# A change to a kernel

A Trainium2 kernel in raw Bass. Each change is traced through the code before it is run; then its result is given, and at the end why.

## The inputs

From the reference program:

~~~python
D_MODEL = 1024
BATCH = 1
SEQ = 1024
DEPTH = 1
GLA_HEADS = 4
GLA_DV = D_MODEL // GLA_HEADS
GLA_DK = GLA_DV // 2
GLA_RANK = 16
GLA_TAU = 16.0
GLA_CHUNK = 64
SWA_HD = 64
SWA_HEADS = D_MODEL // SWA_HD
SWA_KV_HEADS = 2
SWA_WINDOW = 128
ROPE_DIM = SWA_HD // 4
ROPE_THETA = 500000.0
D_FF = 2816
CONV_W = 3
N_BRANCH = 2
LN_EPS = 1e-5
RMS_EPS = 1e-6
ALPHA = (2.0 * DEPTH) ** 0.25
BETA = (8.0 * DEPTH) ** -0.25
N_MOD = 6
SPLITS = (
    GLA_HEADS * GLA_DK,
    GLA_HEADS * GLA_DK,
    GLA_HEADS * GLA_DV,
    GLA_HEADS * GLA_DV,
    GLA_RANK,
    SWA_HEADS * SWA_HD,
    SWA_KV_HEADS * SWA_HD,
    SWA_KV_HEADS * SWA_HD,
    N_BRANCH * D_MODEL,
)
D_IN = sum(SPLITS)
SPLIT_POINTS = tuple(int(v) for v in np.cumsum(SPLITS)[:-1])
_first_inputs = first_inputs
_narrow_inputs = first_inputs
DEPTH_2 = 2
GRID_W = 64
CTX_LEN = 256
N_EVEN = (DEPTH_2 + 1) // 2
N_ODD = DEPTH_2 // 2
NORM_EPS = 1e-6
ROPE_BASE = 10000.0
RET_HEADS = 8
RET_HD = 64
RWKV_HEADS = 8
def setup_inputs(seed=0):
    out = dict(first_inputs(seed))
    for name, value in second_inputs(seed + 1).items():
        if name != "x":
            out[name + "_2"] = value
    return out
def setup_inputs(seed=0):
    import zlib
    import numpy as np
    out = dict(_drawn_inputs(seed))
    spreads = {}
    factors = {}
    for name, (base, spread) in spreads.items():
        noise = np.random.default_rng([zlib.crc32(name.encode()), seed]).standard_normal(out[name].shape)
        drawn = base * np.exp(spread * noise) if base else spread * noise
        out[name] = __import__('jax').numpy.asarray(drawn.astype(out[name].dtype))
    for name, factor in factors.items():
        out[name] = (out[name] * factor).astype(out[name].dtype)
    return out
~~~

## The kernel

This version passes the check below. Parts that the changes do not touch are left out, as marked.

~~~python
import math
from collections import namedtuple
from contextlib import ExitStack, contextmanager
import numpy as np
import concourse.bass as bass
from concourse import mybir
F32 = mybir.dt.float32
I32 = mybir.dt.int32
U32 = mybir.dt.uint32
F32R = mybir.dt.float32r
ALU = mybir.AluOpType
ACT = mybir.ActivationFunctionType
AX_X = mybir.AxisListType.X
P = 128
D = 1024
KC = D // P
SEQ = 1024
NT = SEQ // P
CTX = 256
NTC = CTX // P
ALL = CTX + SEQ
NTA = ALL // P
# ... lines 23 to 25 left out
DMA = 16
@contextmanager
def stage(nc, name, *signals):
    sems = {s: nc.alloc_semaphore(f"{name}_{s}") for s in signals}
    with ExitStack() as mem:
        def sb(label, shape, dt=F32):
            return mem.enter_context(nc.sbuf_tensor(f"{name}_{label}", shape, dt))
        def ps(label, shape=(P, 512), dt=F32):
            return mem.enter_context(nc.psum_tensor(f"{name}_{label}", list(shape), dt))
        with nc.Block() as block:
            yield block, namedtuple("Signals", signals)(**sems), sb, ps
    nc.clear_and_free_semaphores(list(sems.values()))
    nc.all_engine_barrier()
def rows(start, n=P):
    return bass.ds(start, n)
def col_view(vec):
    return vec.rearrange("(k p) -> p k", p=P)
def ada_stage(nc, jobs):
    W = 512
    for n, (cs, w, b, out) in enumerate(jobs):
        M, N = len(cs), w.shape[1]
# ... lines 47 to 50 left out
            bias = sb("bias", [M, N])
# ... lines 52 to 107 left out
def gemm_stage(nc, name, hi, lo, kc, ntiles, w, out, width=512):
    N = w.shape[1]
# ... lines 110 to 117 left out
    half = ntiles // 2
# ... lines 119 to 127 left out
        def strips(eng, body, behind=None):
# ... lines 129 to 150 left out
            def load(st, par, col, wd):
                if not isinstance(st, int) or st >= 2:
                    if split:
                        sp.wait_ge(s.lo_done, st - 1)
                    else:
                        sp.wait_ge(s.mm, (st - 1) * ntiles)
                sp.dma_start(w_buf[:, par, :, :wd], w_v[:, :, bass.ds(col, wd)]).then_inc((s.w_even, s.w_odd)[par], DMA)
# ... lines 158 to 177 left out
            def body(st, par, col, wd):
                if not isinstance(st, int) or st >= 2:
                    eng.wait_ge(s.out_even if par == 0 else s.out_odd, (st - par) * (DMA // 2))
                for t in range(which, ntiles, 2):
                    bank = (par * ntiles + t) % nb
                    eng.wait_ge(s.mm, st * ntiles + t + 1)
                    if which == 0:
                        op = eng.activation(o_buf[:, par, t, :wd], acc[bank][:, :wd], ACT.Copy)
                    else:
                        op = eng.tensor_copy(o_buf[:, par, t, :wd], acc[bank][:, :wd])
                    op.then_inc(free, 1)
# ... lines 189 to 232 left out
    stored = (s.g_out0, s.g_out1, s.g_out2, s.g_out3)
    w_v = w.rearrange("(k p) n -> p k n", p=P)
    chunks, units = len(strips) * KC, len(plan)
    first = [min(u for u in range(units) if plan[u].strip == st) for st in range(len(strips))] + [units]
# ... lines 237 to 239 left out
    def load(eng, c):
        if c < chunks:
            col, wd = strips[c // KC]
            if c >= RAW:
                eng.wait_ge(s.g_lo, c - RAW + 1)
            eng.dma_start(raw[:, c % RAW, :wd], w_v[:, c % KC, col:col + wd]).then_inc(raw_in[c % RAW], DMA)
# ... lines 246 to 261 left out
        wd, bank, tt = strips[st][1], acc[u % 2], slice(tok, tok + P)
# ... lines 263 to 291 left out
    def all_landed(eng, upto=units):
# ... lines 293 to 296 left out
def norm_stage(nc, name, ident, src, row0, ntiles, hT, tok0, norm=None, scale=None, shift=None, weight=None,
               res=None, gate=None, alpha=1.0, affine=None, keep=None, final=None, res_row0=0):
    eps2 = 1e-5 if norm == "ln" else 1e-6
    with stage(nc, name, "rows_in", "x_even", "x_odd", "r_even", "r_odd", "gated", "x_free", "chain", "xn", "turned", "ps_free", "var", "std", "kept_even", "kept_odd", "cols") as (block, s, sb, ps):
# ... lines 301 to 303 left out
        g_row = sb("g_row", [P, D]) if affine else None
# ... lines 305 to 317 left out
        def _(act):
# ... lines 319 to 330 left out
            with act.Fori(0, ntiles // 2) as i:
                for par in range(2):
# ... lines 333 to 335 left out
                    if norm and final is None:
                        act.wait_ge(s.turned, 2 * i + par + 1)
                        for k in range(KC):
                            bank = 2 * par + k // 4
                            op = act.activation(hT[:, k, bass.ds(i * (2 * P) + (tok0 + par * P), P)],
                                                acc[bank][:, (k % 4) * P:(k % 4 + 1) * P], ACT.Identity,
                                                scale=cols[:, 0, k:k + 1], bias=cols[:, 1, k:k + 1])
# ... lines 343 to 379 left out
        def _(pe):
            if norm and final is None:
                pe.sem_inc(s.ps_free, 2)
                with pe.Fori(0, ntiles // 2) as i:
                    for par in range(2):
                        pe.wait_ge(s.xn, 2 * i + par + 1)
                        pe.wait_ge(s.ps_free, 2 * i + par + 1)
                        for k in range(KC):
                            bank = 2 * par + k // 4
# ... lines 389 to 450 left out
C_Q, C_K, C_V, C_R, C_LR, C_QB, C_GA, C_GB = 0, 512, 1024, 2048, 3072, 3088, 4368, 5392
GH, GDK, GDV, CH = 4, 128, 256, 64
# ... lines 453 to 455 left out
def project_stage(nc, name, ident, parts, w, tiles, kinds, hi=None, lo=None, gates=None, alpha=1.0, affine=None, norm="rms", final=None):
# ... lines 457 to 462 left out
    with stage(nc, name, "const", "cols", "w_even", "w_odd", "w_hi", "w_lo", "x_even", "x_odd", "silu", "gated", "turned", "y_hi", "y_lo", "mm", "r_out", "r_free",
# ... lines 464 to 474 left out
        g_row = sb("g_row", [P, D]) if affine else None
# ... lines 476 to 492 left out
        def in_order(step):
            step("turn", 0)
            for t in range(n + 1):
                if t + 1 < n:
                    step("turn", t + 1)
                if t:
                    step("norm", t - 1)
                if t < n:
                    step("mult", t)
                if t:
                    step("back", t - 1)
# ... lines 504 to 590 left out
        def _(act):
# ... lines 592 to 601 left out
            def silu(t):
# ... lines 603 to 608 left out
            def step(what, t):
                if what == "turn":
                    for hf in range(2):
# ... lines 612 to 614 left out
                        act.activation(y_hi[:, t % 2, hf * 4:hf * 4 + 4], by_chunk(pt[hf]), ACT.Copy).then_inc(s.y_hi, 1)
# ... lines 616 to 618 left out
                if what == "norm":
                    for q in range(n_norms):
                        act.wait_ge(s.var, t * n_norms + q + 1)
                        act.activation(rstd[:, 0:1], rstd[:, 1:2], ACT.Sqrt).then_inc(s.std, 1)
                if what == "mult":
                    silu(t + 2)
                    for hf in range(2):
# ... lines 626 to 628 left out
                        act.activation(r[:, hf * 512:(hf + 1) * 512], acc[t % 2][hf][:], ACT.Copy).then_inc(s.r_out, 1)
                if what == "back" and hi is not None:
# ... lines 631 to 636 left out
                    for k in range(KC):
                        act.activation(h[:, k, :], pb[k // 4][:, (k % 4) * P:(k % 4 + 1) * P], ACT.Identity,
                                       scale=cols[:, m, 0, k:k + 1], bias=cols[:, m, 1, k:k + 1])
                    act.drain()
                    act.sem_inc(s.h, 1)
                    act.activation(hi[:, :, rows(tiles[t].row)], h[:], ACT.Copy).then_inc(s.h_hi, 1)
# ... lines 643 to 646 left out
        def _(dve):
            def gated(t):
                if gates and t < n:
                    dve.wait_ge(s.silu, t + 1)
                    dve.tensor_tensor(x[:, t % 2], x[:, t % 2], z[:, t % 2], ALU.mult).then_inc(s.gated, 1)
            def weights(k):
                dve.wait_ge(s.w_hi, k + 1)
                dve.tensor_tensor(w_lo[:, k], raw[:, k % 2], w_hi[:, k], ALU.subtract).then_inc(s.w_lo, 1)
# ... lines 655 to 664 left out
            def norm_of(src_t, dst_t, kind, eps, nth):
# ... lines 666 to 670 left out
                if kind == "rms":
                    dve.scalar_tensor_tensor(rstd[:, 1:2], mv[:, 0:1], mv[:, 0:1], mv[:, 1:2], ALU.mult, ALU.add)
                    dve.drain()
                    dve.tensor_scalar(rstd[:, 1:2], rstd[:, 1:2], eps, None, ALU.add).then_inc(s.var, 1)
                else:
                    dve.tensor_scalar(rstd[:, 1:2], mv[:, 1:2], eps, None, ALU.add).then_inc(s.var, 1)
                dve.wait_ge(s.std, nth + 1)
# ... lines 678 to 684 left out
            def step(what, t):
                if what == "turn":
                    for hf in range(2):
                        dve.wait_ge(s.y_hi, 2 * t + hf + 1)
                        dve.tensor_tensor(y_lo[:, t % 2, hf * 4:hf * 4 + 4], by_chunk(pt[hf]), y_hi[:, t % 2, hf * 4:hf * 4 + 4], ALU.subtract).then_inc(s.y_lo, 1)
# ... lines 690 to 693 left out
                if what == "mult":
                    gated(t + 2)
                if what == "norm":
# ... lines 697 to 702 left out
                    if affine:
                        norm_of(xt, xt, "ln", 1e-5, t * n_norms)
                        dve.tensor_tensor(xt, xt, g_row[:], ALU.mult)
# ... lines 706 to 711 left out
                            dve.wait_ge(s.back, t)
                        if final is not None:
                            dve.wait_ge(kept(t - 1), stores(t - 1))
                    norm_of(xt, xn[:], norm, 1e-5 if norm == "ln" else 1e-6, t * n_norms + n_norms - 1)
                    if final is not None:
                        dve.tensor_tensor(xn[:], xn[:], f_row[:], ALU.mult)
                        dve.drain()
                    dve.sem_inc(s.xn, 1)
                if what == "back" and hi is not None:
                    dve.wait_ge(s.h_hi, t + 1)
                    dve.tensor_tensor(lo[:, :, rows(tiles[t].row)], h[:], hi[:, :, rows(tiles[t].row)], ALU.subtract).then_inc(s.h_lo, 1)
            gated(0)
            gated(1)
            in_order(step)
def gla_tables():
    j, i = np.arange(P)[:, None], np.arange(P)[None, :]
    same = (j // CH) == (i // CH)
    prefix = (same & (j <= i)).astype(np.float32) / 16.0
    suffix = (same & (j > i)).astype(np.float32) / 16.0
# ... lines 731 to 988 stand in the diff
TWO_PI = 2.0 * math.pi
PI_1 = 6.28125
PI_2 = float(np.float32(TWO_PI - PI_1))
PI_3 = float(np.float32(TWO_PI - PI_1 - float(np.float32(TWO_PI - PI_1))))
ROUND = 12582912.0
PI_LIM = 3.1415925
def swa_tables():
    q, k = np.arange(P)[:, None], np.arange(P)[None, :]
    prev = np.where(k > q, 0.0, NEG)
    cur = np.where(k <= q, 0.0, NEG)
    mask = np.concatenate([prev, cur], 1).astype(np.float32)
    first = np.concatenate([np.full((P, P), NEG), cur], 1).astype(np.float32)
    freq = (500000.0 ** (-(np.arange(0, 16, 2, dtype=np.float32) / 16))).astype(np.float32)
    return mask, first, np.tile(freq, NT)[None, :]
def reduced_sine(dve, out, ang, turns, quarter):
    dve.tensor_scalar(turns, ang, 1.0 / TWO_PI, quarter, ALU.mult, ALU.add)
    dve.drain()
    dve.tensor_scalar(turns, turns, ROUND, None, ALU.add)
    dve.drain()
    dve.tensor_scalar(turns, turns, ROUND, None, ALU.subtract)
# ... lines 1009 to 1021 left out
IN_STRIPS = cut(C_QB, C_GA, QB_STRIPS) + cut(C_GA, C_GB + D, 5) + cut(0, C_QB, 7)
# ... lines 1023 to 1026 left out
def in_stage(nc, ident, src, shift_scale, w_in, P1, pos, sinks, t_mask, t_first, t_freq, YB, conds, mods):
    with stage(nc, "g_in", "cond", "silu", "rows_in", "cols_T", "cols", "in_even", "in_odd", "var", "std", "xn", "in_T", "h", "h_hi", "h_lo",
               "m_even", "m_odd", "mb0", "mb1", "mb2", "mb3", "m_acc", "m_mm", "m_res", "m_out_even", "m_out_odd", "const", "init", "arg", "table", "x_even", "x_odd", "roped", "turned", "qkT", "scores", "s_free",
               "neg_max", "probs", "p_turned", "p_copied", "pv", "y", "stored", *G_SIGNALS) as (block, s, sb, ps):
        G = 4
        hi = sb("hi", [P, KC, SEQ], F32R)
        lo = sb("lo", [P, KC, SEQ], F32R)
        gemm = gemm_units(s, sb, ps, hi, lo, w_in, IN_STRIPS,
                          [Unit(st, t * P, P1[t * P:(t + 1) * P, c:c + wd]) for st, (c, wd) in enumerate(IN_STRIPS) for t in range(NT)])
# ... lines 1036 to 1043 left out
        mask = sb("mask", [P, 1, 256])
# ... lines 1045 to 1048 left out
        qT = sb("qT", [P, 8, P])
        kT = sb("kT", [P, 2, 2, P])
# ... lines 1051 to 1070 left out
        ones = sb("ones", [P, 1])
        pt = ps("pt", [P, 8, P])
        pS = ps("pS", [P, 4, 256])
        po = ps("po", [P, 2 * G, SHD])
        pm = ps("pm", [P, 2, MOD_W])
        x_in = sc[:].rearrange("p a h k -> p a (h k)")
        xn, h = pT[:, 0].rearrange("p c t -> p (c t)"), pT[:, 1]
        def in_order(norm, turn_in, unit, step, mod):
            norm(0)
            norm(1)
            turn_in(0)
            for u in range(gemm.units):
                if u + 2 < NT:
                    norm(u + 2)
                if u + 1 < NT:
                    turn_in(u + 1)
                unit(u)
                v = u - SWA_FROM
                if 0 <= v < NT * SWA_STEPS:
                    step(v // SWA_STEPS, v % SWA_STEPS)
                if u >= MOD_FROM:
                    mod(u - MOD_FROM)
# ... lines 1093 to 1165 left out
        def _(pe):
# ... lines 1167 to 1182 left out
            def weigh(t, q):
# ... lines 1184 to 1186 left out
                for h in range(4):
                    hd = 4 * q + h
                    kv, slot = hd // 8, (h % 2) * 2 + h // 2
# ... lines 1190 to 1240 left out
        def _(act):
# ... lines 1242 to 1293 left out
            def first(t):
# ... lines 1295 to 1565 left out
        kv = sb("kv", [P, NTA, 2, 4, HD])
        run = sb("run", [P, 2, 2, 4, HD])
        qT = sb("qT", [P, 4, P])
        kT = sb("kT", [P, 4, P])
        qd = sb("qd", [P, 2, 2, 4, P])
        am = sb("am", [P, 2, 2, 4, P])
        sq = sb("sq", [P, HN, HD])
        ss = sb("ss", [P, HN])
        rs = sb("rs", [P, HN, 1])
# ... lines 1575 to 1577 left out
        pq = ps("pq", [P, 4, P])
        pk = ps("pk", [P, 4, P])
        pa = [ps(f"pa{i}", [P, 4, P]) for i in range(2)]
        po = ps("po", [P, HN, HD])
# ... lines 1582 to 1597 left out
        def later(t, least=1):
# ... lines 1599 to 1871 left out
    def in_order(part):
        for what, n in order():
            if what != "slot":
                part(what, n)
                continue
            for k in share(n, FILTER_SLOTS, NT):
                part("scale", k)
                if k + 1 < NT:
                    part("filter", k + 1)
            for k in share(n - SPEC_FROM, SPEC_SLOTS, UNITS):
                if k:
                    part("spec_out", k - 1)
                part("spec", k)
# ... lines 1885 to 1898 left out
        sq = sb("sq", [P, HN, HD])
        ss = sb("ss", [P, HN, 1])
# ... lines 1901 to 1988 left out
            def part(what, t):
                par = t % 2
                if what == "dots":
                    pool.wait_ge(s.k_done, t + 1)
                    tile, done = slice(t * P, (t + 1) * P), (s.stored_even, s.stored_odd)[par]
                    pool.dma_start(PC[tile, 1024:1536], okk[:, par]).then_inc(done, DMA)
                    pool.dma_start(PC[tile, 1536:], dots[:, par]).then_inc(done, DMA)
                    pool.dma_start(PD[:, tile, :].rearrange("d p n -> p d n"), od[:, par].rearrange("p d a n -> p d (a n)")).then_inc(done, DMA)
                if what == "spec_out":
                    pool.wait_ge(s.s_out, t + 1)
                    fr, o, n = t // 4, t // 2 % 2, t % 2
                    pool.dma_start(KS[o, fr * P:(fr + 1) * P, n * 2 * HYW:(n + 1) * 2 * HYW], so[:, par].rearrange("p a c -> p (a c)")).then_inc((s.ks_even, s.ks_odd)[par], DMA)
# ... lines 2001 to 2212 left out
        before = (j < t) if d == 0 else (j > t)
        mid = (j < 64) if d == 0 else (j >= 64)
# ... lines 2215 to 2228 left out
def rwkv_stage(nc, ident, PC, PD, t_sums, t_ends, t_pairs, t_level, t_eye16, AD, TD, RW):
# ... lines 2230 to 2233 left out
    halves = [slice(0, HD), slice(HD, P)]
    BY_TILE = [(h + 4 * (g ^ turn), g) for turn in range(2) for h in range(HN // 2) for g in range(2)]
    PERIOD = (("inv_out", 0), ("right", -1), ("X2_out", -1), ("tri_in", 1), ("T2", -1), ("keep", -1), ("solve0", 1), ("solve1", 1), ("inv_in", 0),
              ("right_out", -1), ("T2_out", -1), ("turn1", 2), ("turn1_out", 2), ("turn0", 2), ("X0", 0), ("X0_out", 0), ("u", -1), ("turn0_out", 2),
              ("pairs0", 2), ("T0", 0), ("solve2", 1), ("pairs1", 2), ("u_out", -1), ("pairs0_out", 2), ("load_in", 3), ("pairs2", 2),
              ("T0_out", 0), ("out", -1), ("pairs1_out", 2), ("solve3", 1), ("pairs3", 2), ("pairs2_out", 2), ("late_keys", 2), ("X1", 0),
              ("m", -1), ("sums", 3), ("flip", 1), ("pairs3_out", 2), ("load_v", 2), ("scale", 0), ("X1_out", 0), ("out_out", -1), ("sums_out", 3),
              ("m_out", -1), ("T1", 0), ("late", 3), ("late_out", 3), ("T1_out", 0), ("weigh", 3), ("tri_out", 2), ("X2", 0))
# ... lines 2242 to 2244 left out
    def in_order(part):
        for at in range(-3, UNITS + 1):
            for what, ahead in PERIOD:
                n = at + ahead
                if 0 <= n < UNITS:
                    part(what, n, n // 2, n % 2)
# ... lines 2251 to 2256 left out
    with stage(nc, "rwkv", "const", "init", "in_f", "in_b", "v_f", "v_b", "gsum", "exps", "late", "ew", "turned0", "turned1", "turned_out", "cleared", "amat", "a_out", "mc",
# ... lines 2258 to 2274 left out
        kT = sb("kT", [P, 4, P])
# ... lines 2276 to 2281 left out
        T = sb("T", [P, HN, HD])
# ... lines 2283 to 2357 left out
            def part(what, n, i, d):
                if what == "late_keys":
                    pool.wait_ge((s.in_f, s.in_b)[d], (i + 1) * (3 * DMA))
                    pool.wait_ge(s.exps, 2 * n + 2)
                    wait(pool, s.m_mm, n - 3)
                    pool.tensor_tensor(lat[:, n % 4, 0], xd[:, d, 2], ex[:, 3], ALU.mult)
                    pool.tensor_tensor(lat[:, n % 4, 1], xd[:, d, 1], ex[:, 3], ALU.mult)
                    pool.drain()
                    pool.sem_inc(s.late, 1)
                if what == "out_out":
                    pool.wait_ge(s.o_out, n + 1)
                    pool.dma_start(RW[d, tokens(i, d), :], O[:, d]).then_inc((s.stored_f, s.stored_b)[d], DMA)
# ... lines 2370 to 2630 left out
        sq = sb("sq", [P, HN, HD])
        mean = sb("mean", [P, HN, 1])
        var = sb("var", [P, HN, 1])
        y = sb("y", [P, 2, 512])
        arrived = lambda eng, i, par: eng.wait_ge((s.x_even, s.x_odd)[par], i * (5 * DMA) + 5 * DMA)
# ... lines 2636 to 2639 left out
            def load(i, par):
                t = rows(i * (2 * P) + par * P)
                done = (s.x_even, s.x_odd)[par]
                if not isinstance(i, int):
                    sp.wait_ge(s.y_done, 2 * i + (par - 1))
                for d in range(2):
                    sp.dma_start(x[:, par, d], RW[d, t, :]).then_inc(done, DMA)
                sp.dma_start(v[:, par].rearrange("p h d -> p (h d)"), PC[t, 512:1024]).then_inc(done, DMA)
                sp.dma_start(dot[:, par, :, 0], PC[t, 1536:1536 + HN]).then_inc(done, DMA)
                sp.dma_start(z[:, par], U2[t, U_WZ:U_SHIFT]).then_inc(done, DMA)
# ... lines 2650 to 2736 left out
    decay = np.exp(-t * deltas).astype(np.float32)
    th = math.pi * ((np.outer(n, 2 * np.arange(HALF) + 1)) % 4096) / 2048
    both = np.stack([np.cos(th), np.sin(th)], 1).astype(np.float32)
    both = both.reshape(NT // 2, P, 2, 2, FCH, P)
# ... lines 2741 to 2744 left out
    before, behind = np.ones((P, NT), np.float32), np.ones((P, NT), np.float32)
    before[0, 0] = 0.0
# ... lines 2747 to 2770 left out
        bias = sb("bias", [HR, 512])
        pt = ps("pt")
        pb = ps("pb")
        def in_order(unit, step, bias_step):
            for u in range(gemm.units):
                unit(u)
                if KC <= u < KC + 2 * NB_STEPS and u % 2 == 0:
                    bias_step((u - KC) // 2)
                v = u - SC_FROM
                if 0 <= v < NT * SC_STEPS:
                    step(v // SC_STEPS, v % SC_STEPS)
# ... lines 2782 to 3042 left out
        kT = sb("kT", [P, HP * ALL])
        qT = sb("qT", [P, HP * SEQ + GRID_C])
        vc = sb("vc", [P, NTC, 512])
        vl = sb("vl", [P, 2 * NT, 512])
        bias = sb("bias", [P, HP * NR, GRID_C])
# ... lines 3048 to 3213 left out
    prefix, suffix, causal = gla_tables()
    mask, first, freq = swa_tables()
# ... lines 3216 to 3218 left out
    feats, decay, fwd, inv = hyena_tables()
# ... lines 3220 to 3250 left out
    P1 = scratch("P1", SEQ, T["w_in"].shape[2])
    YB, Y1, X1, D1, X2 = (scratch(n, SEQ, D) for n in ("YB", "Y1", "X1", "D1", "X2"))
# ... lines 3253 to 3270 left out
    with nc.sbuf_tensor("ident", [P, P], F32) as ident:
# ... lines 3272 to 3323 left out
~~~

## The check

Each version is built for the chip and then run in the instruction-level simulator with its race detector on. The run must end, and the outputs must be finite and agree with the reference within bounds. A version can fail by a data race, a semaphore race, a deadlock, NaN or inf, wrong values, a read of memory that it has not written, or a refusal by the build. The simulator fills memory that was never written with NaN and refuses most reads of bytes that still belong to an earlier tile.

## Change 1, to the kernel above

~~~diff
--- before.py
+++ after.py
@@ -731,258 +731,293 @@
     causal = np.tile((same & (j <= i)).astype(np.uint32), (1, GH))
     return prefix, suffix, causal
 def gla_stage(nc, ident, P1, w_lr, b_lr, norm_g, t_prefix, t_suffix, t_causal, YB, Y1):
-    with stage(nc, "gla", "const", "init", "x_even", "x_odd", "lrT", "lrT_c", "z", "abs", "ln1", "g", "turned", "gsum", "dmid",
-               "e_cum", "e_mid", "gla_ops", "scoresT", "masked", "kv", "state", "o_done", "sq", "var", "std", "e_gate", "gb_even", "gb_odd", "b_gate", "b_free", "y", "stored") as (block, s, sb, ps):
-        x_all = sb("x_all", [P, 2, C_QB])
+    PERIOD = (("mask", 0), ("state_a", 0), ("gsum", 1), ("turn_q", 1), ("dmid", 1), ("exp", 1), ("attend", 0), ("kv_b", 0),
+              ("mid", 1), ("gates", 0), ("silu", 1), ("ops", 1), ("turn_k", 1), ("square", 0), ("var", 0), ("state_b", 0), ("kmid", 1),
+              ("scores", 1), ("kv_a", 1), ("y", 0), ("out", 0), ("load", 3))
+    def in_order(part):
+        for t in range(-1, NT):
+            for what, later in PERIOD:
+                if 0 <= t + later < NT:
+                    part(what, t + later)
+    with stage(nc, "gla", "const", "init", "lr_in", "x0", "x1", "x2", "ga_even", "ga_odd", "gb_even", "gb_odd", "lrT", "lrT_c", "z",
+               "ln", "g", "qT", "kT", "gcum", "gsuf", "e_cum", "dmid", "e_mid", "ops", "kmid", "scores", "masked", "kv", "state", "o_done",
+               "sq", "var", "std", "e_gate", "gated", "b_gate", "b_free", "y", "stored_even", "stored_odd") as (block, s, sb, ps):
+        x_all = sb("x_all", [P, 3, C_LR])
         ga = sb("ga", [P, 2, D])
-        wlr = sb("wlr", [16, 512])
-        blr = sb("blr", [1, 512])
-        ones = sb("ones", [1, P])
+        gb = sb("gb", [P, 2, D])
+        yb = sb("yb", [P, 2, D])
+        lr = sb("lr", [P, NT, 16])
+        lrT = sb("lrT", [17, SEQ])
+        wlr = sb("wlr", [17, 512])
         g_row = sb("g_row", [P, GH, GDV])
         prefix = sb("prefix", [P, P])
         suffix = sb("suffix", [P, P])
         causal = sb("causal", [P, GH * P], U32)
-        lrT = sb("lrT", [16, P])
-        za = sb("za", [P, 512])
-        g = sb("g", [P, 512])
+        za = sb("za", [P, NT, 512])
+        g = sb("g", [P, NT, 512])
         dmid = sb("dmid", [P, GH * 2, CH])
         mid = sb("mid", [P, GH * 2, 1])
-        e_cum = sb("e_cum", [P, 512])
+        e_cum = sb("e_cum", [P, 2, 512])
         e_suf = sb("e_suf", [P, 512])
         e_up = sb("e_up", [P, 512])
         e_dn = sb("e_dn", [P, 512])
         qmid = sb("qmid", [P, 512])
         kmid = sb("kmid", [P, 512])
-        qz = sb("qz", [P, 2, GH, P])
-        kout = sb("kout", [P, 512])
-        am = sb("am", [P, 512])
-        S0 = sb("S0", [P, GH, GDV])
-        S1 = sb("S1", [P, GH, GDV])
+        qz = sb("qz", [P, 2, 2, GH, P])
+        kout = sb("kout", [P, 2, 512])
+        am = sb("am", [P, 2, 512])
+        S = sb("S", [P, 3, GH, GDV])
         sq = sb("sq", [P, GDV])
         ss = sb("ss", [P, GH])
         rs = sb("rs", [P, GH])
-        eg = sb("eg", [P, 2, D])
-        y = sb("y", [P, GH, GDV])
-        gb = sb("gb", [P, 2, D])
-        yb = sb("yb", [P, 2, D])
-        pz = ps("pz")
-        pq = ps("pq")
-        pk = ps("pk")
-        pg = ps("pg", [P, 1024])
-        po = ps("po", [P, GH, GDV])
-        pl = ps("pl")
+        eg = sb("eg", [P, 2, 2, D])
+        y = sb("y", [P, 2, GH, GDV])
+        bank = [ps(f"b{n}") for n in range(8)]
+        head = lambda first, h: bank[first + h // 2][:, h % 2 * GDV:(h % 2 + 1) * GDV]
+        def x_in(eng, t):
+            eng.wait_ge((s.x0, s.x1, s.x2)[t % 3], (t // 3 + 1) * DMA)
         @block.sync
         def _(sp):
-            sp.dma_start(wlr[:], w_lr).then_inc(s.const, DMA)
-            sp.dma_start(blr[:], b_lr.rearrange("(a n) -> a n", a=1)).then_inc(s.const, DMA)
+            def part(what, t):
+                if what != "load":
+                    return
+                if t >= 3:
+                    sp.wait_ge(s.kv, 2 * (t - 3) + 2)
+                    sp.wait_ge(s.gated, t - 2)
+                sp.dma_start(x_all[:, t % 3], P1[t * P:(t + 1) * P, 0:C_LR]).then_inc((s.x0, s.x1, s.x2)[t % 3], DMA)
+            sp.dma_start(lr[:], P1[:, C_LR:C_LR + 16].rearrange("(t p) r -> p t r", p=P)).then_inc(s.lr_in, DMA)
+            sp.dma_start(wlr[0:16], w_lr).then_inc(s.const, DMA)
+            sp.dma_start(wlr[16:17], b_lr.rearrange("(a n) -> a n", a=1)).then_inc(s.const, DMA)
             sp.dma_start(prefix[:], t_prefix).then_inc(s.const, DMA)
             sp.dma_start(suffix[:], t_suffix).then_inc(s.const, DMA)
+            part("load", 0)
             sp.dma_start(causal[:], t_causal).then_inc(s.const, DMA)
             for h in range(GH):
                 sp.dma_start(g_row[:, h, :], norm_g.partition_broadcast(P)).then_inc(s.const, DMA)
-            def load(i, par):
-                if not isinstance(i, int):
-                    sp.wait_ge(s.y, 2 * i + (par - 1))
-                tile = rows(i * (2 * P) + par * P)
-                sp.dma_start(x_all[:, par], P1[tile, 0:C_QB]).then_inc((s.x_even, s.x_odd)[par], DMA)
-                sp.dma_start(ga[:, par], P1[tile, C_GA:C_GB]).then_inc((s.x_even, s.x_odd)[par], DMA)
-                if not isinstance(i, int):
-                    sp.wait_ge(s.b_free, 2 * i + (par - 1))
-                sp.dma_start(gb[:, par], P1[tile, C_GB:C_GB + D]).then_inc((s.gb_even, s.gb_odd)[par], DMA)
-                sp.dma_start(yb[:, par], YB[tile, :]).then_inc((s.gb_even, s.gb_odd)[par], DMA)
-            load(0, 0)
-            load(0, 1)
-            with sp.Fori(1, NT // 2) as i:
-                load(i, 0)
-                load(i, 1)
+            part("load", 1)
+            in_order(part)
         @block.gpsimd
         def _(pool):
-            with pool.Fori(0, NT // 2) as i:
-                for par in range(2):
-                    t = 2 * i + par
+            def load(t):
+                par, tile = t % 2, slice(t * P, (t + 1) * P)
+                if t >= 2:
+                    pool.wait_ge(s.e_gate, t - 1)
+                pool.dma_start(ga[:, par], P1[tile, C_GA:C_GB]).then_inc((s.ga_even, s.ga_odd)[par], DMA)
+                pool.dma_start(gb[:, par], P1[tile, C_GB:C_GB + D]).then_inc((s.gb_even, s.gb_odd)[par], DMA)
+                pool.dma_start(yb[:, par], YB[tile, :]).then_inc((s.gb_even, s.gb_odd)[par], DMA)
+            def part(what, t):
+                par = t % 2
+                if what == "out":
                     pool.wait_ge(s.b_gate, t + 1)
                     pool.tensor_tensor(yb[:, par], yb[:, par], gb[:, par], ALU.mult)
                     pool.drain()
                     pool.wait_ge(s.y, t + 1)
-                    yf = y[:].rearrange("p h v -> p (h v)")
+                    yf = y[:, par].rearrange("p h v -> p (h v)")
                     pool.tensor_tensor(yf, yf, yb[:, par], ALU.add)
                     pool.drain()
-                    pool.sem_inc(s.b_free, 1)
-                    pool.dma_start(Y1[rows(i * (2 * P) + par * P), :], yf).then_inc(s.stored, DMA)
-            pool.wait_ge(s.stored, NT * DMA)
-        def arrived(eng, t, par):
-            eng.wait_ge((s.x_even, s.x_odd)[par], (t - par) * DMA + 2 * DMA)
+                    pool.dma_start(Y1[t * P:(t + 1) * P, :], yf).then_inc((s.stored_even, s.stored_odd)[par], DMA)
+                    if t + 2 < NT:
+                        load(t + 2)
+            load(0)
+            load(1)
+            in_order(part)
+            pool.wait_ge(s.stored_even, NT // 2 * DMA)
+            pool.wait_ge(s.stored_odd, NT // 2 * DMA)
         @block.tensor
         def _(pe):
+            def part(what, t):
+                x, par = x_all[:, t % 3], t % 2
+                if what == "gsum":
+                    if t == 0:
+                        pe.wait_ge(s.g, 2)
+                    else:
+                        pe.wait_ge(s.g, NT)
+                        pe.wait_ge(s.dmid, t)
+                        pe.wait_ge(s.e_cum, t)
+                    for h in range(GH):
+                        op = pe.matmul(bank[1][:, h * P:(h + 1) * P], g[:, t, h * P:(h + 1) * P], prefix[:], start=True, stop=True)
+                    op.then_inc(s.gcum, 1)
+                    pe.matmul(bank[0][:], suffix[:], g[:, t], start=True, stop=True).then_inc(s.gsuf, 1)
+                if what == "turn_q":
+                    x_in(pe, t)
+                    if t == 0:
+                        pe.wait_ge(s.g, 3)
+                    else:
+                        pe.wait_ge(s.ops, t)
+                    for h in range(GH):
+                        op = pe.transpose(bank[2][:, h * P:(h + 1) * P], x[:, C_Q + h * P:C_Q + (h + 1) * P], ident[:])
+                    op.then_inc(s.qT, 1)
+                if what == "turn_k":
+                    if t == 0:
+                        pe.wait_ge(s.g, 4)
+                    else:
+                        pe.wait_ge(s.masked, t)
+                    for h in range(GH):
+                        op = pe.transpose(bank[3][:, h * P:(h + 1) * P], x[:, C_K + h * P:C_K + (h + 1) * P], ident[:])
+                    op.then_inc(s.kT, 1)
+                if what == "scores":
+                    pe.wait_ge(s.kmid, t + 1)
+                    for h in range(GH):
+                        op = pe.matmul(bank[3][:, h * P:(h + 1) * P], kmid[:, h * P:(h + 1) * P], qmid[:, h * P:(h + 1) * P], start=True, stop=True)
+                    op.then_inc(s.scores, 1)
+                if what in ("kv_a", "kv_b"):
+                    half = slice(0, CH) if what == "kv_a" else slice(CH, P)
+                    if what == "kv_b":
+                        pe.wait_ge(s.state, 2 * t + 1)
+                    elif t == 0:
+                        pe.wait_ge(s.g, 6)
+                    else:
+                        pe.wait_ge(s.state, 2 * t)
+                    for h in range(GH):
+                        op = pe.matmul(head(4, h), kout[half, par, h * P:(h + 1) * P], x[half, C_V + h * GDV:C_V + (h + 1) * GDV], start=True, stop=True)
+                    op.then_inc(s.kv, 1)
+                if what == "attend":
+                    pe.wait_ge(s.masked, t + 1)
+                    pe.wait_ge(s.state, 2 * t + 1)
+                    if t == 0:
+                        pe.wait_ge(s.g, NT)
+                    else:
+                        pe.wait_ge(s.y, t)
+                    for h in range(GH):
+                        pe.matmul(head(6, h), am[:, par, h * P:(h + 1) * P], x[:, C_V + h * GDV:C_V + (h + 1) * GDV], start=True, stop=False)
+                        pe.matmul(head(6, h), qz[:, par, 0, h, :], S[:, 2 * t % 3, h, :], start=False, stop=False)
+                        op = pe.matmul(head(6, h), qz[:, par, 1, h, :], S[:, (2 * t + 1) % 3, h, :], start=False, stop=True)
+                    op.then_inc(s.o_done, 1)
+            pe.wait_ge(s.lr_in, DMA)
+            for t in range(NT):
+                op = pe.transpose(bank[6 + t // 4][:16, t % 4 * P:(t % 4 + 1) * P], lr[:, t], ident[:])
+            op.then_inc(s.lrT, 1)
+            pe.wait_ge(s.lrT_c, 1)
             pe.wait_ge(s.const, 9 * DMA)
-            pe.wait_ge(s.init, 1)
-            def turn(t, par):
-                x = x_all[:, par]
-                arrived(pe, t, par)
-                pe.transpose(pl[:16, :P], x[:, C_LR:C_LR + 16], ident[:]).then_inc(s.lrT, 1)
-                for h in range(GH):
-                    pe.transpose(pq[:, h * P:(h + 1) * P], x[:, C_Q + h * P:C_Q + (h + 1) * P], ident[:])
-                for h in range(GH):
-                    op = pe.transpose(pk[:, h * P:(h + 1) * P], x[:, C_K + h * P:C_K + (h + 1) * P], ident[:])
-                op.then_inc(s.turned, 1)
-            def gate(t):
-                pe.wait_ge(s.lrT_c, t + 1)
-                pe.matmul(pz[:], lrT[:], wlr[:], start=True, stop=False)
-                pe.matmul(pz[:], ones[:], blr[:], start=False, stop=True).then_inc(s.z, 1)
-            def attend(t, par, more):
-                x = x_all[:, par]
-                pe.wait_ge(s.g, t + 1)
-                for h in range(GH):
-                    pe.matmul(pg[:, h * P:(h + 1) * P], g[:, h * P:(h + 1) * P], prefix[:], start=True, stop=True)
-                pe.matmul(pg[:, 512:], suffix[:], g[:], start=True, stop=True).then_inc(s.gsum, 1)
-                pe.wait_ge(s.gla_ops, t + 1)
-                for h in range(GH):
-                    op = pe.matmul(pz[:, h * P:(h + 1) * P], kmid[:, h * P:(h + 1) * P], qmid[:, h * P:(h + 1) * P], start=True, stop=True)
-                op.then_inc(s.scoresT, 1)
-                for h in range(GH):
-                    op = pe.matmul(pg[:, h * GDV:(h + 1) * GDV], kout[:CH, h * P:(h + 1) * P], x[:CH, C_V + h * GDV:C_V + (h + 1) * GDV], start=True, stop=True)
-                op.then_inc(s.kv, 1)
-                if more:
-                    turn(t + 1, 1 - par)
-                pe.wait_ge(s.masked, t + 1)
-                if more:
-                    gate(t + 1)
-                pe.wait_ge(s.state, 2 * t + 1)
-                if not isinstance(t, int) or t:
-                    pe.wait_ge(s.y, t)
-                for h in range(GH):
-                    pe.matmul(po[:, h, :], am[:, h * P:(h + 1) * P], x[:, C_V + h * GDV:C_V + (h + 1) * GDV], start=True, stop=False)
-                    pe.matmul(po[:, h, :], qz[:, 0, h, :], S0[:, h, :], start=False, stop=False)
-                    op = pe.matmul(po[:, h, :], qz[:, 1, h, :], S1[:, h, :], start=False, stop=True)
-                op.then_inc(s.o_done, 1)
-                for h in range(GH):
-                    op = pe.matmul(pg[:, h * GDV:(h + 1) * GDV], kout[CH:, h * P:(h + 1) * P], x[CH:, C_V + h * GDV:C_V + (h + 1) * GDV], start=True, stop=True)
-                op.then_inc(s.kv, 1)
-            turn(0, 0)
-            gate(0)
-            attend(0, 0, True)
-            attend(1, 1, True)
-            with pe.Fori(1, NT // 2 - 1) as i:
-                for par in range(2):
-                    attend(2 * i + par, par, True)
-            attend(NT - 2, 0, True)
-            attend(NT - 1, 1, False)
+            for t in range(NT):
+                pe.matmul(bank[t][:], lrT[:, t * P:(t + 1) * P], wlr[:], start=True, stop=True).then_inc(s.z, 1)
+            in_order(part)
         @block.scalar
         def _(act):
-            def low_rank(t):
-                act.wait_ge(s.lrT, t + 1)
-                act.activation(lrT[:], pl[:16, :P], ACT.Copy).then_inc(s.lrT_c, 1)
-            def log_gate(t):
+            def part(what, t):
+                par = t % 2
+                if what == "exp":
+                    act.wait_ge(s.gcum, t + 1)
+                    if t >= 2:
+                        act.wait_ge(s.state, 2 * t - 2)
+                    act.activation(e_cum[:, par], bank[1][:], ACT.Exp)
+                    act.wait_ge(s.gsuf, t + 1)
+                    if t:
+                        act.wait_ge(s.ops, t)
+                    act.activation(e_suf[:], bank[0][:], ACT.Exp).then_inc(s.e_cum, 1)
+                if what == "mid":
+                    act.wait_ge(s.dmid, t + 1)
+                    if t:
+                        act.wait_ge(s.kmid, t)
+                    act.activation(e_up[:], dmid[:], ACT.Exp)
+                    act.activation(e_dn[:], dmid[:], ACT.Exp, scale=-1.0).then_inc(s.e_mid, 1)
+                if what == "silu":
+                    x_in(act, t)
+                    if t >= 2:
+                        act.wait_ge(s.y, t - 1)
+                    act.activation(eg[:, par, 0], x_all[:, t % 3, C_R:C_R + D], ACT.Silu)
+                    act.wait_ge((s.ga_even, s.ga_odd)[par], (t // 2 + 1) * DMA)
+                    act.activation(eg[:, par, 1], ga[:, par], ACT.Sigmoid).then_inc(s.e_gate, 1)
+                    act.wait_ge((s.gb_even, s.gb_odd)[par], (t // 2 + 1) * (2 * DMA))
+                    act.activation(gb[:, par], gb[:, par], ACT.Sigmoid).then_inc(s.b_gate, 1)
+                if what == "square":
+                    act.wait_ge(s.o_done, t + 1)
+                    if t:
+                        act.wait_ge(s.y, t)
+                    for h in range(GH):
+                        act.activation(sq[:], head(6, h), ACT.Square, accum_out=ss[:, h:h + 1])
+                        act.drain()
+                    act.sem_inc(s.sq, 1)
+                    act.wait_ge(s.var, t + 1)
+                    act.activation(rs[:], ss[:], ACT.Sqrt).then_inc(s.std, 1)
+            act.wait_ge(s.init, 1)
+            act.wait_ge(s.lrT, 1)
+            for n in range(2):
+                op = act.activation(lrT[0:16, n * 512:(n + 1) * 512], bank[6 + n][:16], ACT.Copy)
+            op.then_inc(s.lrT_c, 1)
+            for t in range(NT):
                 act.wait_ge(s.z, t + 1)
-                act.activation(za[:], pz[:], ACT.Abs)
-                act.drain()
-                act.activation(za[:], za[:], ACT.Exp, scale=-1.0)
-                act.drain()
-                act.activation(za[:], za[:], ACT.Ln, bias=1.0).then_inc(s.ln1, 1)
-            def body(t, par, more):
-                act.wait_ge(s.gsum, t + 1)
-                act.activation(e_cum[:], pg[:, :512], ACT.Exp)
-                act.activation(e_suf[:], pg[:, 512:], ACT.Exp).then_inc(s.e_cum, 1)
-                act.wait_ge(s.dmid, t + 1)
-                act.activation(e_up[:], dmid[:], ACT.Exp)
-                act.activation(e_dn[:], dmid[:], ACT.Exp, scale=-1.0).then_inc(s.e_mid, 1)
-                if more:
-                    low_rank(t + 1)
-                arrived(act, t, par)
-                if not isinstance(t, int) or t:
-                    act.wait_ge(s.y, t)
-                act.activation(eg[:, 0], x_all[:, par, C_R:C_R + D], ACT.Sigmoid)
-                act.activation(eg[:, 1], ga[:, par], ACT.Sigmoid).then_inc(s.e_gate, 1)
-                act.wait_ge((s.gb_even, s.gb_odd)[par], (t - par) * DMA + 2 * DMA)
-                act.activation(gb[:, par], gb[:, par], ACT.Sigmoid).then_inc(s.b_gate, 1)
-                if more:
-                    log_gate(t + 1)
-                act.wait_ge(s.o_done, t + 1)
-                for h in range(GH):
-                    act.activation(sq[:], po[:, h, :], ACT.Square, accum_out=ss[:, h:h + 1])
-                    act.drain()
-                act.sem_inc(s.sq, 1)
-                act.wait_ge(s.var, t + 1)
-                act.activation(rs[:], ss[:], ACT.Sqrt).then_inc(s.std, 1)
-            low_rank(0)
-            log_gate(0)
-            body(0, 0, True)
-            body(1, 1, True)
-            with act.Fori(1, NT // 2 - 1) as i:
-                for par in range(2):
-                    body(2 * i + par, par, True)
-            body(NT - 2, 0, True)
-            body(NT - 1, 1, False)
+                act.activation(za[:, t], bank[t][:], ACT.Abs)
+            act.drain()
+            halves = [za[:, n * NT // 2:(n + 1) * NT // 2] for n in range(2)]
+            for v in halves:
+                act.activation(v, v, ACT.Exp, scale=-1.0)
+            act.drain()
+            for v in halves:
+                act.activation(v, v, ACT.Ln, bias=1.0).then_inc(s.ln, 1)
+            in_order(part)
         @block.vector
         def _(dve):
-            dve.memset(ones[:], 1.0)
-            dve.memset(S0[:], 0.0)
+            scale = float(GDK) ** -0.5
+            def part(what, t):
+                x, par = x_all[:, t % 3], t % 2
+                if what == "dmid":
+                    dve.wait_ge(s.gcum, t + 1)
+                    cum = bank[1][:].rearrange("p (c j) -> p c j", j=CH)
+                    dve.tensor_copy(mid[:], cum[:, :, CH // 2 - 1:CH // 2])
+                    dve.drain()
+                    dve.tensor_tensor(dmid[:], cum, mid[:].broadcast_to([P, 2 * GH, CH]), ALU.subtract).then_inc(s.dmid, 1)
+                if what == "ops":
+                    x_in(dve, t)
+                    dve.wait_ge(s.e_cum, t + 1)
+                    dve.wait_ge(s.qT, t + 1)
+                    if t >= 2:
+                        dve.wait_ge(s.o_done, t - 1)
+                    q4 = bank[2][:].rearrange("p (h c j) -> p h c j", h=GH, c=2)
+                    e4 = e_cum[:, par].rearrange("p (h c j) -> p h c j", h=GH, c=2)
+                    for c in range(2):
+                        dve.scalar_tensor_tensor(qz[:, par, c, :, c * CH:(c + 1) * CH], q4[:, :, c, :], scale, e4[:, :, c, :], ALU.mult, ALU.mult)
+                    dve.tensor_tensor(kout[:, par], x[:, C_K:C_K + 512], e_suf[:], ALU.mult)
+                    dve.wait_ge(s.e_mid, t + 1)
+                    dve.scalar_tensor_tensor(qmid[:], bank[2][:], scale, e_up[:], ALU.mult, ALU.mult)
+                    dve.drain()
+                    dve.sem_inc(s.ops, 1)
+                if what == "kmid":
+                    dve.wait_ge(s.kT, t + 1)
+                    dve.tensor_tensor(kmid[:], bank[3][:], e_dn[:], ALU.mult).then_inc(s.kmid, 1)
+                if what == "mask":
+                    dve.wait_ge(s.const, 9 * DMA)
+                    dve.wait_ge(s.scores, t + 1)
+                    dve.copy_predicated(am[:, par], causal[:], bank[3][:]).then_inc(s.masked, 1)
+                if what in ("state_a", "state_b"):
+                    n = 2 * t + (what == "state_b")
+                    if t:
+                        dve.wait_ge(s.o_done, t)
+                    dve.wait_ge(s.kv, n + 1)
+                    for h in range(GH):
+                        last = h * P + n % 2 * CH + CH - 1
+                        op = dve.scalar_tensor_tensor(S[:, (n + 1) % 3, h, :], S[:, n % 3, h, :], e_cum[:, par, last:last + 1], head(4, h), ALU.mult, ALU.add)
+                    op.then_inc(s.state, 1)
+                    dve.drain()
+                if what == "gates":
+                    dve.wait_ge(s.e_gate, t + 1)
+                    dve.tensor_tensor(eg[:, par, 1], eg[:, par, 1], g_row[:].rearrange("p h v -> p (h v)"), ALU.mult)
+                    dve.drain()
+                    dve.tensor_tensor(eg[:, par, 0], eg[:, par, 0], eg[:, par, 1], ALU.mult).then_inc(s.gated, 1)
+                if what == "var":
+                    dve.wait_ge(s.sq, t + 1)
+                    dve.tensor_scalar(ss[:], ss[:], 1.0 / GDV, 1e-6, ALU.mult, ALU.add).then_inc(s.var, 1)
+                if what == "y":
+                    dve.wait_ge(s.std, t + 1)
+                    dve.reciprocal(rs[:], rs[:])
+                    dve.drain()
+                    if t >= 2:
+                        dve.wait_ge((s.stored_even, s.stored_odd)[par], t // 2 * DMA)
+                    for h in range(GH):
+                        op = dve.scalar_tensor_tensor(y[:, par, h, :], head(6, h), rs[:, h:h + 1], eg[:, par, 0, h * GDV:(h + 1) * GDV], ALU.mult, ALU.mult)
+                    op.then_inc(s.y, 1)
+                    dve.drain()
+            dve.memset(lrT[:], 1.0)
+            dve.drain()
+            dve.sem_inc(s.init, 1)
+            dve.memset(S[:, 0], 0.0)
             dve.memset(qz[:], 0.0)
             dve.memset(am[:], 0.0)
             dve.drain()
-            dve.sem_inc(s.init, 1)
-            dve.wait_ge(s.const, 9 * DMA)
-            def decay(t):
-                dve.wait_ge(s.ln1, t + 1)
-                dve.scalar_tensor_tensor(g[:], pz[:], 0.0, za[:], ALU.min, ALU.subtract).then_inc(s.g, 1)
-            def body(t, par, more=True):
-                x = x_all[:, par]
-                arrived(dve, t, par)
-                dve.wait_ge(s.e_cum, t + 1)
-                cum = pg[:, :512].rearrange("p (c j) -> p c j", j=CH)
-                dve.tensor_copy(mid[:], cum[:, :, CH // 2 - 1:CH // 2])
-                dve.drain()
-                dve.tensor_tensor(dmid[:], cum, mid[:].broadcast_to([P, 2 * GH, CH]), ALU.subtract).then_inc(s.dmid, 1)
-                dve.wait_ge(s.turned, t + 1)
-                scale = float(GDK) ** -0.5
-                q4 = pq[:].rearrange("p (h c j) -> p h c j", h=GH, c=2)
-                e4 = e_cum[:].rearrange("p (h c j) -> p h c j", h=GH, c=2)
-                for c in range(2):
-                    dve.scalar_tensor_tensor(qz[:, c, :, c * CH:(c + 1) * CH], q4[:, :, c, :], scale, e4[:, :, c, :], ALU.mult, ALU.mult)
-                dve.tensor_tensor(kout[:], x[:, C_K:C_K + 512], e_suf[:], ALU.mult)
-                dve.wait_ge(s.e_mid, t + 1)
-                dve.scalar_tensor_tensor(qmid[:], pq[:], scale, e_up[:], ALU.mult, ALU.mult)
-                dve.tensor_tensor(kmid[:], pk[:], e_dn[:], ALU.mult)
-                dve.drain()
-                dve.sem_inc(s.gla_ops, 1)
-                dve.wait_ge(s.init, 1)
-                dve.wait_ge(s.scoresT, t + 1)
-                dve.copy_predicated(am[:], causal[:], pz[:])
-                dve.drain()
-                dve.sem_inc(s.masked, 1)
-                for c, (old, new) in enumerate(((S0, S1), (S1, S0))):
-                    dve.wait_ge(s.kv, 2 * t + c + 1)
-                    for h in range(GH):
-                        last = h * P + c * CH + CH - 1
-                        dve.scalar_tensor_tensor(new[:, h, :], old[:, h, :], e_cum[:, last:last + 1], pg[:, h * GDV:(h + 1) * GDV], ALU.mult, ALU.add)
-                    dve.drain()
-                    dve.sem_inc(s.state, 1)
-                if more:
-                    decay(t + 1)
-                dve.wait_ge(s.e_gate, t + 1)
-                dve.tensor_tensor(eg[:, 0], eg[:, 0], x[:, C_R:C_R + D], ALU.mult)
-                dve.tensor_tensor(eg[:, 1], eg[:, 1], g_row[:].rearrange("p h v -> p (h v)"), ALU.mult)
-                dve.drain()
-                dve.tensor_tensor(eg[:, 0], eg[:, 0], eg[:, 1], ALU.mult)
-                dve.wait_ge(s.sq, t + 1)
-                dve.tensor_scalar(ss[:], ss[:], 1.0 / GDV, 1e-6, ALU.mult, ALU.add).then_inc(s.var, 1)
-                dve.wait_ge(s.std, t + 1)
-                dve.reciprocal(rs[:], rs[:])
-                dve.drain()
-                if not isinstance(t, int) or t:
-                    dve.wait_ge(s.stored, t * DMA)
-                for h in range(GH):
-                    dve.scalar_tensor_tensor(y[:, h, :], po[:, h, :], rs[:, h:h + 1], eg[:, 0, h * GDV:(h + 1) * GDV], ALU.mult, ALU.mult)
-                dve.drain()
-                dve.sem_inc(s.y, 1)
-            decay(0)
-            body(0, 0)
-            body(1, 1)
-            with dve.Fori(1, NT // 2 - 1) as i:
-                for par in range(2):
-                    body(2 * i + par, par)
-            body(NT - 2, 0)
-            body(NT - 1, 1, more=False)
+            for t in range(NT):
+                dve.wait_ge(s.ln, 2 * t // NT + 1)
+                dve.scalar_tensor_tensor(g[:, t], bank[t][:], 0.0, za[:, t], ALU.min, ALU.subtract).then_inc(s.g, 1)
+            in_order(part)
 SH, SHD, SKV = 16, 64, 2
 NEG = -1.0e30
 ROPE_F = 8
~~~

### Trace

1. Hunks in order.
   - PERIOD/in_order: a software pipeline with t from -1 to 7.
   - Signals: 39 names replace the old set.
   - Buffers: x_all has 3 slots of 3072 columns. ga, gb, yb, e_cum, qz, kout, am, eg and y have 2. S has 3. za and g hold all 8 tiles. lr and a 17-row lrT/wlr are new.
   - PSUM: eight one-bank tensors b0..b7.
   - SP: x loads, lr and constants. Pool: ga/gb/yb loads and the output.
   - PE: all gate matmuls first, then the parts.
   - ACT: a batched log gate and a Silu.
   - DVE: the parts, with `op.then_inc` before `drain`.

2. Space. x_all 36864, ga+gb+yb 24576, za+g 32768, eg 16384, S 12288, qz 8192, y 8192 make 139264 bytes. The rest (lr 512, lrT 4096, wlr 2048, g_row 4096, tables 3072, dmid+mid 2080, e_cum 4096, three e buffers 6144, qmid+kmid 4096, kout+am 8192, sq+ss+rs 1056) adds 39488. The total is 178752, plus ident 512, below the usable 208 KiB. PSUM takes exactly 8 banks, and no other PSUM tensor is printed as open.

3. Prologue. Does lrT hold ones in row 16? `dve.memset(lrT[:], 1.0)`, a drain and init precede ACT's copy of rows 0:16. PE waits lrT_c, so both writes are behind it. wlr row 16 comes by DMA. const has 2 + 2 + 1 + 4 = 9 DMAs, matching `9 * DMA`. The transposes put tiles 0-3 in bank 6 and 4-7 in bank 7 as [16,128], and z[6], z[7] overwrite them only after lrT_c. K=17 gives z plus bias in one matmul.

4. Log gate. Abs of bank t waits z. One drain, Exp on tiles 0:4 and 4:8, a second drain, then Ln with one inc per half. DVE waits `2 * t // NT + 1`: t=3 gives 1, t=4 gives 2. It reads bank t after ACT's Abs, through ln. The formula min(z,0) - ln(1+exp(-|z|)) is unchanged.

5. Reuse of the banks after that. gsum(0) takes banks 0 and 1 at g>=2, turn_q(0) bank 2 at g>=3, turn_k(0) bank 3 at g>=4, kv_a(0) banks 4,5 at g>=6, attend(0) banks 6,7 at g>=8. Each count is the number of banks DVE has finished reading, so each holds.

6. Steady reuse of the banks.
   - gsum(t) waits dmid t and e_cum t, covering both readers of bank 1 and ACT on bank 0.
   - turn_q(t) waits ops t, which follows a drain.
   - turn_k(t) waits masked t; scores waits kmid t+1.
   - kv_b waits state 2t+1 and kv_a waits state 2t.
   - attend waits y t, which also follows ACT's squares through std.
   No PE write meets a reader.

7. Two readers of bank 1. ACT's exp waits `s.gcum, t + 1`, and DVE's dmid waits the same. The old code had DVE wait e_cum first. Can both read bank 1 at once? For t=1 nothing orders them, so yes. Both only read, so no data dependence is broken. The Trainium skill's PSUM page says different engines reading one bank and quadrant at the same time still collide on silicon. Whether the simulator's detector raises read against read is not shown by the printed lines. This stays open.

8. S slots. state_a(t) has n=2t and writes (2t+1)%3; state_b writes (2t+2)%3. At t=1 these are slot 0 and slot 1. attend(0) read slots 0 and 1, and both states wait o_done 1. attend(1) reads slots 2 and 0 at state>=3. At t=7 it reads slots 14%3=2 and 15%3=0, and state_b(7) writes slot 1. A drain stands between successive states.

9. Double buffers.
   - exp(t) overwrites e_cum[par] at state >= 2t-2, so t=2 needs state 2, both states of tile 0.
   - e_suf waits ops t; e_up and e_dn wait kmid t.
   - The dmid buffer is rewritten after DVE's own wait on e_mid in the previous ops.
   - qmid and kmid are rewritten in ops(t), after mask(t-1) waited scores t.
   - qz waits o_done t-1. kout of tile t-2 was also used by kv_b, which follows attend on PE; does that escape? DVE's state_b(t-2) waited kv 2(t-2)+2 before ops(t), so it is ordered.
   - am[par] is covered by state_a(t-1)'s o_done wait.

10. x_all. SP issues loads 0 and 1 by hand; in_order starts at load 2. load(3) waits kv 2 and gated 1. kv 2 follows attend(0) on PE, which completes in program order, and DVE's kout read. gated 1 follows ACT's Silu of x 0. x0 then rises from 16 to 32 after every wait for 16. Columns end at 3072, matching C_R + D.

11. Gates and output. eg[par] is rewritten by silu(t) at y >= t-1, so y(t-2) is finished. Silu replaces sigmoid times x, the same function. ga reload waits e_gate; gb and yb reload follow Pool's drained multiply after b_gate. ACT waits two DMAs on gb_even/odd per tile before b_gate, so yb has landed as well. y(t) waits stored_par >= t//2*16: y(2) waits 16 and y(7) waits 48. The final waits are 64 each, four stores per parity. g_row is safe because mask(0) waited const.

12. Statistics. square(t) waits y t before writing ss, so var and the reciprocal are done. Each accum has a drain, and sqrt follows var.

13. Signals on the last op. state and y attach the increment to head 3 and drain afterwards. Are heads 0-2 finished? The Trainium skill's tensor-engine page calls the VectorE queue strict FIFO, so head 3 starts last. The old ACT pair e_cum/e_suf signalled that way.

14. Deadlock, iteration t=0. PE: gsum1, turn_q1 (ops 1), attend0 (masked 1, state 1), kv_b0, turn_k1, scores1 (kmid 2), kv_a1 (state 2). DVE: mask0, state_a0, dmid1, gates0 (e_gate 1 from the previous trip), ops1 (e_cum 2, qT 2, e_mid 2), var0 (sq 1), state_b0, kmid1, y0. ACT: exp1, mid1 (dmid 2, kmid 1), silu1, square0. ops1 needs mid1, which needs dmid1, earlier on DVE. var0 needs square0, which needs o_done 1, available after state_a0. No cycle. silu2 in the next trip needs ga load(2), issued by out(0) after y 1; silu3 needs load(3), after y 2, which precedes it. The last trip omits the t+1 parts and leaves the same chain.

15. Weighing. Every written buffer and bank has a closing wait, the counts agree and space fits. The riskiest new access is the slot reuse in x_all, closed by `sp.wait_ge(s.kv, 2 * (t - 3) + 2)` with `sp.wait_ge(s.gated, t - 2)`. The remaining doubt is the unordered ACT and DVE read of bank 1, which would be a bank conflict if reads are checked against reads. The forecast is a pass, with that as the main reservation.

Verdict before the run: it passes the check (chance of passing: 66 in 100).

### Result

The version failed with a data race.

~~~text
PsumBankConflict: PSUM bank conflict (core 0): Activation READ(gla_b1) and the earlier DVE READ(gla_b1) both use PSUM bank 1, partitions 0-31, and nothing orders them: the earlier instruction is DVE instruction #1188 and engine Activation is only synchronized with DVE instructions through #1181.
Prior Instruction I-9820 : DVE TensorCopy wait:S[gla_gcum]>=1 out=[dt.float32@gla_mid_set:[[8, 128], [1, 8]]] in=[dt.float32@gla_b1_set+31:[[512, 128], [64, 8]]] 
Current Instruction I-9562 : ACT Activation wait:S[gla_gcum]>=1 out=[dt.float32@gla_e_cum_set:[[1024, 128], [1, 512]]] in=[dt.float32@gla_b1_set:[[512, 128], [1, 512]], 0, 1, 0] func=ActivationFunctionType.Exp 
~~~

## Trying a fix

Step 7 found this fault: DVE's `mid` copy (#1188) and ACT's first `Exp` both read gla_b1 behind `gla_gcum` >= 1 only, with ACT synchronized through #1181. ACT must wait for `dmid`, which counts both DVE reads and which `mid` already awaits.

~~~diff
--- before.py
+++ after.py
@@ -899,4 +899,5 @@
                 if what == "exp":
                     act.wait_ge(s.gcum, t + 1)
+                    act.wait_ge(s.dmid, t + 1)
                     if t >= 2:
                         act.wait_ge(s.state, 2 * t - 2)
~~~

`dmid` rises on DVE's second read of bank 1, so both reads precede the `Exp` in every tile, and `gsum` already waits for both engines. DVE's `dmid(t)` needs only `gcum`, `mask(t-1)` and `state_a(t-1)`, none of which needs `exp(t)`, so no cycle forms. The other banks keep one reader at a time. A slip hidden elsewhere in the rewritten stage, or values outside the bounds, remain the main risk. Chance of passing: 84 in 100.

The patched version passed the check.

The run confirms that one order between the two readers of bank 1 is enough for the check; the patched version was not run on a chip. The patch cures the fault and gives up the overlap of the `Exp` with both `dmid` reads. The forecast's "needs only" is false: on DVE `dmid(t)` also stands behind all earlier parts, such as `kmid(t-1)` and `y(t-2)`, though none needs `exp(t)`.

## Why change 1 failed

The rule that decides stands on the Trainium skill's PSUM page, and the check enforces it: two different engines must not access one bank and 32-partition quadrant at the same time, reads against reads included. The old kernel was protected by `dve.wait_ge(s.e_cum, t + 1)`, which came after ACT's `pg` reads.

A chip would be harmed when the reads overlap: that page reports `PSUM_COLLISION` (status 1004) and mostly wrong data for ScalarE and VectorE reads. That they overlap here is likely, but not run.

The trace in hindsight. Step 7 found the exact pair and the lost `e_cum` wait, then left it open with "Both only read, so no data dependence is broken" and a doubt that the detector raises read against read, which step 15 repeated as "if reads are checked against reads". Step 15 then gave "Every written buffer and bank has a closing wait" as a ground for a pass, although this bank had no order between its two readers.

What step 7 says of t=1 holds at t=0 as well, where both wait `gcum` at 1, and that is the pair in the message.

Step 13 took "head 3 starts last" as completion of heads 0 to 2. The check passed the patched version, which keeps those lines, so they are not the reported fault, and that pass settles nothing about the chip.

Step 9 says that `qmid` and `kmid` are both rewritten in ops(t). Only `qmid` is; `kmid` is rewritten in the part kmid(t), which comes later on DVE, so the wait on scores t still covers it.

The sums of step 2 recount correctly.

To carry over. When a change replaces one engine's wait on another engine's signal by a wait on the shared producer, list every pair of engines that now touch the same PSUM bank and quadrant, and require an order even when both only read.
